# A change to a kernel

A Trainium2 kernel in Tile for eight cores. Each change is traced through the code before it is run; then its result is given, and at the end why.

## The inputs

From the reference program:

~~~python
D_MODEL = 1024
BATCH = 1
SEQ = 256
DEPTH = 2
CHUNK = 64
WINDOW = 128
WIN_CHUNKS = WINDOW // CHUNK
BAND = (WIN_CHUNKS + 1) * CHUNK
HEAD_DIM = 64
ATTN_WIDTH = D_MODEL // 2
N_Q_HEADS = ATTN_WIDTH // HEAD_DIM
N_KV_HEADS = N_Q_HEADS // 4
KV_WIDTH = N_KV_HEADS * HEAD_DIM
LRU_WIDTH = D_MODEL
LRU_BLOCKS = 16
LRU_BLOCK = LRU_WIDTH // LRU_BLOCKS
CONV_WIDTH = 4
LRU_C = 8.0
N_MEM = 256
MEM_HEADS = 4
MEM_WIDTH = D_MODEL // 2
MEM_HEAD_DIM = MEM_WIDTH // MEM_HEADS
N_BRANCH = 3
D_FF = 11 * D_MODEL // 4
EPS = 1e-6
IN_WIDTH = ATTN_WIDTH + 2 * KV_WIDTH + 2 * LRU_WIDTH + MEM_WIDTH + N_BRANCH * D_MODEL
kernel_name = 'hybrid_swa_rglru_memory_macaron'
~~~

The reference program's inputs, by name, type and shape, before any split over the cores:

~~~text
x: bfloat16 [1, 256, 1024]
mem: bfloat16 [1, 256, 1024]
ffn1_norm: bfloat16 [2, 1024]
ffn1_w_gate: bfloat16 [2, 1024, 2816]
ffn1_w_up: bfloat16 [2, 1024, 2816]
ffn1_w_down: bfloat16 [2, 2816, 1024]
mix_norm: bfloat16 [2, 1024]
w_in: bfloat16 [2, 1024, 6400]
gate_bias: bfloat16 [2, 3072]
attn_sinks: bfloat16 [2, 8]
w_attn_out: bfloat16 [2, 512, 1024]
conv_w: bfloat16 [2, 4, 1024]
conv_b: bfloat16 [2, 1024]
lru_wa: bfloat16 [2, 16, 64, 64]
lru_ba: bfloat16 [2, 1024]
lru_wx: bfloat16 [2, 16, 64, 64]
lru_bx: bfloat16 [2, 1024]
lru_lambda: bfloat16 [2, 1024]
w_lru_out: bfloat16 [2, 1024, 1024]
mem_norm: bfloat16 [2, 1024]
w_mem_kv: bfloat16 [2, 1024, 1024]
w_mem_out: bfloat16 [2, 512, 1024]
w_out: bfloat16 [2, 1024, 1024]
ffn2_norm: bfloat16 [2, 1024]
ffn2_w_gate: bfloat16 [2, 1024, 2816]
ffn2_w_up: bfloat16 [2, 1024, 2816]
ffn2_w_down: bfloat16 [2, 2816, 1024]
final_norm: bfloat16 [1024]
~~~

## The kernel

This version passes the check below. Lines that stand in the diff are not repeated here, as marked.

~~~python
import numpy as np
import concourse.bass as bass
from concourse import mybir
BF = mybir.dt.bfloat16
F16 = mybir.dt.float16
F32 = mybir.dt.float32
I32 = mybir.dt.int32
ALU = mybir.AluOpType
ACTF = mybir.ActivationFunctionType
AX = mybir.AxisListType
CORES = ("core_a", "core_b", "hbm")
G8 = [list(range(8))]
DEPTH = 2
EPS = 1e-6
XR, YR, QK, CQ, VV, GG, WIN = 0, 128, 256, 384, 512, 576, 960
def input_shard_spec():
    return {
        "ffn1_w_gate": (None, None, CORES),
        "ffn1_w_up": (None, None, CORES),
        "ffn1_w_down": (None, CORES, None),
        "ffn2_w_gate": (None, None, CORES),
        "ffn2_w_up": (None, None, CORES),
        "ffn2_w_down": (None, CORES, None),
        "mix_norm": (None, CORES),
        "ffn2_norm": (None, CORES),
        "final_norm": (CORES,),
        "attn_sinks": (None, CORES),
        "w_attn_out": (None, None, CORES),
        "conv_w": (None, None, CORES),
        "conv_b": (None, CORES),
        "lru_wa": (None, CORES, None, None),
        "lru_ba": (None, CORES),
        "lru_wx": (None, CORES, None, None),
        "lru_bx": (None, CORES),
        "lru_lambda": (None, CORES),
        "w_lru_out": (None, None, CORES),
        "w_mem_out": (None, None, CORES),
        "w_out": (None, None, CORES),
    }
def _bias_table():
    q = np.arange(256)
    k = np.arange(256)
    dist = np.abs(q[:, None] - k[None, :]).astype(np.float32)
    dc = q[:, None] // 64 - k[None, :] // 64
# ... lines 45 to 51 stand in the diff
def kernel(tc, ins, outs):
    nc = tc.nc
    V, S, PE, GP, SY = nc.vector, nc.scalar, nc.tensor, nc.gpsimd, nc.sync
    NB = 2 * (7 * DEPTH)
    pid = nc.sync.partition_id()
    pidg = nc.gpsimd.partition_id()
    bias_tab = nc.inline_tensor(_bias_table(), name="alibi_bias")
    ident_np = nc.inline_tensor(np.eye(128, dtype=np.float32), name="ident_f32")
    from contextlib import ExitStack
    es = ExitStack()
    with es:
        const = es.enter_context(tc.sbuf_pool(name="const", bufs=1))
        wp = es.enter_context(tc.sbuf_pool(name="wp", bufs=1))
        wf = es.enter_context(tc.sbuf_pool(name="wf", bufs=2))
        evp = es.enter_context(tc.sbuf_pool(name="evp", bufs=1))
        wk = es.enter_context(tc.sbuf_pool(name="wk", bufs=2))
        pp = es.enter_context(tc.psum_pool(name="pp", bufs=8))
        def ps(shape, dt=F32):
            return pp.tile(shape, dt, name="ps", tag="ps")
        bufs = {}
        for l in range(DEPTH):
            for t in range(2):
# ... lines 74 to 81 stand in the diff
            sem = cc.sems[sem_of[key]]
            kw = {"rearrange": pattern} if alltoall else {"repeat": pattern}
            inc = cc.remote_dma_broadcast_einops(dst[:], src, remote_sem=sem, **kw)
            cc.wait_inc(sem, inc, acquire=[dst[:]])
        chain = []
        DEPTHQ = 3
        SYNC = mybir.DependencyInfo(mybir.DependencyClass.Sync, mybir.DependencyReason.DATA)
        def wload(out, in_):
            i = SY.dma_start(out=out, in_=in_)
            if len(chain) >= DEPTHQ:
                tc.add_manual_dep(i.ins, chain[-DEPTHQ].ins.name, SYNC, reason="pace weight loads")
            chain.append(i)
        def rows(ap):
            return ap.rearrange("(k p) n -> p k n", p=128)
        W = {}
        def load_ffn(n, l):
            for nm in ("gate", "up"):
                src = rows(ins[f"ffn{n}_w_{nm}"][l])
                tl = wf.tile([128, 8, 352], BF, name=f"w{nm}", tag=f"w{nm}")
                for k in (0, 4):
                    wload(tl[:, k:k + 4, :], src[:, k:k + 4, :])
                W[nm, n, l] = tl
            tl = wf.tile([128, 3, 1024], BF, name="wdown", tag="wdown")
            src = ins[f"ffn{n}_w_down"][l]
            wload(tl[:, 0:2, :], src[0:256, :].rearrange("(k p) n -> p k n", p=128))
# ... lines 107 to 113 stand in the diff
                                (QK + 64, pid // 4 * 64 + 512, 64), (CQ, hm * 128 + 2816, 128),
                                (VV, pid // 4 * 64 + 640, 64), (GG, pid * 128 + 3328, 128),
                                (GG + 128, pid * 128 + 4352, 128), (GG + 256, pid * 128 + 5376, 128)):
                wload(tl[:, :, dst:dst + n], src[:, :, bass.ds(off, n)])
            W["in", l] = tl
        def load_memkv(l):
            tl = wp.tile([128, 8, 192], BF, name=f"wmkv{l}")
            src = rows(ins["w_mem_kv"][l])
            wload(tl[:, :, 0:128], src[:, :, bass.ds(pid // 2 * 128, 128)])
            wload(tl[:, :, 128:192], src[:, :, bass.ds(pid * 64 + 512, 64)])
            W["mkv", l] = tl
        def load_br(l):
            tl = wp.tile([128, 8, 128], BF, name=f"wam{l}")
            wload(tl[0:64], ins["w_attn_out"][l].rearrange("(r p) n -> p r n", p=64))
            wload(tl[64:128], ins["w_mem_out"][l].rearrange("(r p) n -> p r n", p=64))
            W["am", l] = tl
            tl = wp.tile([128, 8, 128], BF, name=f"wlru{l}")
            wload(tl[:], rows(ins["w_lru_out"][l]))
            W["lru", l] = tl
            tl = wp.tile([128, 8, 128], BF, name=f"wout{l}")
            wload(tl[:], rows(ins["w_out"][l]))
            W["out", l] = tl
        x_tok = wp.tile([128, 2, 1024], BF, name="x_tok", tag="k4", bufs=3)
        xin = ins["x"][0].rearrange("(t p) n -> p t n", p=128)
        SY.dma_start(out=x_tok[:, 0, :], in_=xin[:, 0, :])
        SY.dma_start(out=x_tok[:, 1, :], in_=xin[:, 1, :])
        x_own = const.tile([128, 2, 128], BF, name="x_own")
# ... lines 141 to 149 stand in the diff
        GP.dma_start(out=prow[13:14, :], in_=ins["final_norm"][:].rearrange("(o p) -> o p", o=1))
        GP.dma_start(out=prow[14:22, :], in_=ins["conv_w"].rearrange("l j c -> (l j) c"))
        GP.dma_start(out=prow[22:24, :], in_=ins["conv_b"][:, :])
        GP.dma_start(out=prow[24:26, :], in_=ins["lru_ba"][:, :])
        GP.dma_start(out=prow[26:28, :], in_=ins["lru_bx"][:, :])
        GP.dma_start(out=prow[28:30, :], in_=ins["lru_lambda"][:, :])
        GP.dma_start(out=prow[30:36, :], in_=ins["gate_bias"].rearrange("l (b c) -> (l b) c", b=3)[:, bass.ds(pidg * 128, 128)])
        GP.dma_start(out=prow[36:52, :], in_=ins["mem_norm"].rearrange("l (k p) -> (l k) p", p=128))
        sink_row = const.tile([1, 2], BF, name="sink_row")
        GP.dma_start(out=sink_row[:], in_=ins["attn_sinks"].rearrange("l o -> o l"))
# ... lines 160 to 168 stand in the diff
        load_ffn(1, 1)
        load_win(1)
        load_memkv(1)
        load_br(1)
        load_ffn(2, 1)
        blk = {}
        for l in range(DEPTH):
            for nm in ("wa", "wx"):
                tl = const.tile([128, 128], BF, name=f"blk_{nm}{l}")
                V.memset(tl[:], 0.0)
                for j in range(2):
                    GP.dma_start(out=tl[64 * j:64 * j + 64, 64 * j:64 * j + 64], in_=ins[f"lru_{nm}"][l, j])
                blk[nm, l] = tl
        identb = const.tile([128, 128], BF, name="identb")
        V.tensor_copy(identb[:], identf[:])
        identh = const.tile([128, 128], F16, name="identh")
        V.tensor_copy(identh[:], identf[:])
        onesf = const.tile([128, 128], F32, name="onesf")
        V.memset(onesf[:], 1.0)
        onesb = const.tile([128, 1], BF, name="onesb")
# ... lines 189 to 259 stand in the diff
                for l in range(DEPTH):
# ... lines 261 to 344 stand in the diff
                PE.matmul(p[:], identb[:], ev[:, r, :], start=(r == 0), stop=(r == 7))
            if rb is None:
                V.scalar_tensor_tensor(xres[t][:], p[:], 0.25, xres[t][:], ALU.mult, ALU.add)
            else:
# ... lines 349 to 465 stand in the diff
            V.tensor_tensor(gz[:], pG[:], rb[:].unsqueeze(1).to_broadcast([128, 3, 128]), ALU.mult)
            gt = wk.tile([128, 3, 128], F32, name="gt")
# ... lines 468 to 539 stand in the diff
~~~

## The check

Each version is built for the chip and then run in the instruction-level simulator with its race detector on. The run must end, and the outputs must be finite and agree with the reference within bounds. A version can fail by a data race, a semaphore race, a deadlock, NaN or inf, wrong values, a read of memory that it has not written, or a refusal by the build. The simulator fills memory that was never written with NaN and refuses most reads of bytes that still belong to an earlier tile. Tile gives a tile its slot at its first write; tiles of one tag take their slots in the order in which the code first writes them, while other ready work may be reordered; a deadlock over slots is found when the kernel is built.

## Change 1, to the kernel above

~~~diff
--- before.py
+++ after.py
@@ -45,7 +45,7 @@
     ok = (dc >= 0) & (dc <= 2)
     tab = np.zeros((8, 128, 384), np.float32)
     for h in range(8):
-        b = np.where(ok, -np.float32(2.0 ** (-(h + 1))) * dist, np.float32(-1e30))
+        b = np.where(ok, np.float32(2.0 ** (-(h + 1))) * dist, np.float32(1e30))
         tab[h, :, 0:128] = b[0:128, 0:128]
         tab[h, :, 128:384] = b[128:256, :]
     return tab
@@ -74,8 +74,11 @@
                 for nm, shp in (("b1", [128, 8, 128]), ("a1", [128, 8, 130]), ("c", [128, 8, 2, 128]),
                                 ("d", [128, 8, 128]), ("e", [128, 8, 130]), ("b2", [128, 8, 128]),
                                 ("a2", [128, 8, 130])):
-                    bufs[nm, l, t] = evp.tile(shp, BF, name=f"rx_{nm}_{l}_{t}")
-        cc = es.enter_context(tc.collective(replica_groups=G8, shared_outs=[b[:] for b in bufs.values()], sems=NB))
+                    if l == 0:
+                        bufs[nm, l, t] = evp.tile(shp, BF, name=f"rx_{nm}_{t}")
+                    else:
+                        bufs[nm, l, t] = bufs[nm, 0, t]
+        cc = es.enter_context(tc.collective(replica_groups=G8, shared_outs=[b[:] for k, b in bufs.items() if k[1] == 0], sems=NB))
         sem_of = {k: i for i, k in enumerate(bufs)}
         def send(key, src, pattern, alltoall=False):
             dst = bufs[key]
@@ -107,7 +110,7 @@
             wload(tl[0:96, 2, :], src[256:352, :])
             W["down", n, l] = tl
         def load_win(l):
-            tl = wp.tile([128, 8, WIN], BF, name=f"win{l}", tag="win")
+            tl = wp.tile([128, 8, WIN], BF, name=f"win{l}")
             src = rows(ins["w_in"][l])
             hm = pid // 2
             for dst, off, n in ((XR, pid * 128 + 768, 128), (YR, pid * 128 + 1792, 128), (QK, pid * 64, 64),
@@ -141,9 +144,10 @@
         SY.dma_start(out=x_own[:], in_=xin[:, :, bass.ds(pid * 128, 128)])
         identf = const.tile([128, 128], F32, name="identf")
         S.dma_start(out=identf[:], in_=ident_np[:, :])
+        prow0 = const.tile([8, 128], BF, name="prow0")
+        S.dma_start(out=prow0[:], in_=ins["ffn1_norm"][0].rearrange("(k p) -> k p", p=128))
         prow = const.tile([128, 128], BF, name="prow")
         V.memset(prow[:], 0.0)
-        GP.dma_start(out=prow[0:8, :], in_=ins["ffn1_norm"][0].rearrange("(k p) -> k p", p=128))
         GP.dma_start(out=prow[8:10, :], in_=ins["mix_norm"][:, :])
         GP.dma_start(out=prow[10:12, :], in_=ins["ffn2_norm"][:, :])
         GP.dma_start(out=prow[12:13, :], in_=ins["ffn1_norm"][1:2, bass.ds(pidg * 128, 128)])
@@ -160,9 +164,9 @@
         abias = const.tile([128, 384], F32, name="abias")
         GP.dma_start(out=abias[:], in_=bias_tab[bass.ds(pidg, 1), :, :].rearrange("o p k -> (o p) k"))
         load_ffn(1, 0)
+        load_win(0)
         mem_tok = wp.tile([128, 2, 1024], BF, name="mem_tok", tag="k4", bufs=3)
         wload(mem_tok[:], ins["mem"][0].rearrange("(t p) n -> p t n", p=128))
-        load_win(0)
         load_memkv(0)
         load_br(0)
         load_ffn(2, 0)
@@ -189,71 +193,101 @@
         V.memset(onesb[:], 1.0)
         onesrow = const.tile([1, 128], BF, name="onesrow")
         V.memset(onesrow[:], 1.0)
+        g_ffn1_0 = const.tile([128, 8], F32, name="g_ffn1_0")
+        pt = ps([128, 8], BF)
+        PE.transpose(pt[:, :], prow0[:], identb[0:8, 0:8])
+        V.tensor_copy(g_ffn1_0[:], pt[:])
         par = const.tile([128, 52], F32, name="par")
-        pt = ps([128, 128], BF)
-        PE.transpose(pt[:, :], prow[:], identb[:])
-        V.tensor_copy(par[:], pt[:, 0:52])
-        g_ffn1_0 = par[:, 0:8]
         def pcol(i):
             return par[:, i:i + 1]
-        sink = const.tile([128, 2], F32, name="sink")
-        pt = ps([128, 2])
-        PE.matmul(pt[:], onesrow[:], sink_row[:], start=True, stop=True)
-        V.tensor_copy(sink[:], pt[:])
-        nlam = const.tile([128, 2], F32, name="nlam")
-        V.tensor_scalar(nlam[:], par[:, 28:30], -1.0, None, ALU.mult)
-        absl = const.tile([128, 2], F32, name="absl")
-        V.tensor_tensor(absl[:], par[:, 28:30], nlam[:], ALU.max)
-        el = const.tile([128, 2], F32, name="el")
-        S.activation(el[:], absl[:], ACTF.Exp, scale=-1.0)
-        sp = const.tile([128, 2], F32, name="sp")
-        S.activation(sp[:], el[:], ACTF.Ln, bias=1.0)
-        V.scalar_tensor_tensor(sp[:], nlam[:], 0.0, sp[:], ALU.max, ALU.add)
+        nsink = const.tile([128, 2], F32, name="nsink")
         cdec = const.tile([128, 2], F32, name="cdec")
-        V.tensor_scalar(cdec[:], sp[:], -4.0, None, ALU.mult)
         hbias = const.tile([128, 12], F32, name="hbias")
-        V.tensor_scalar(hbias[:], par[:, 24:36], 0.5, None, ALU.mult)
-        def rsqrt32(ss, pool):
-            x = pool.tile([128, 1], F32, name="nr_x")
-            V.tensor_scalar(x[:], ss[:], 1024 * EPS, None, ALU.add)
-            y = pool.tile([128, 1], I32, name="nr_y0")
-            V.tensor_scalar(y[:], x[:].bitcast(I32), -0.5, float(0x5F3759DF), ALU.mult, ALU.add)
+        convd = {}
+        def load_params():
+            pt = ps([128, 128], BF)
+            PE.transpose(pt[:, :], prow[:], identb[:])
+            V.tensor_copy(par[:], pt[:, 0:52])
+            V.tensor_scalar(hbias[:], par[:, 24:36], 0.5, None, ALU.mult)
+            pt = ps([128, 2])
+            PE.matmul(pt[:], onesrow[:], sink_row[:], start=True, stop=True)
+            V.tensor_scalar(nsink[:], pt[:], -1.0, None, ALU.mult)
+            nlam = const.tile([128, 2], F32, name="nlam")
+            V.tensor_scalar(nlam[:], par[:, 28:30], -1.0, None, ALU.mult)
+            absl = const.tile([128, 2], F32, name="absl")
+            V.tensor_tensor(absl[:], par[:, 28:30], nlam[:], ALU.max)
+            el = const.tile([128, 2], F32, name="el")
+            S.activation(el[:], absl[:], ACTF.Exp, scale=-1.0)
+            sp = const.tile([128, 2], F32, name="sp")
+            S.activation(sp[:], el[:], ACTF.Ln, bias=1.0)
+            V.scalar_tensor_tensor(sp[:], nlam[:], 0.0, sp[:], ALU.max, ALU.add)
+            V.tensor_scalar(cdec[:], sp[:], -4.0, None, ALU.mult)
+            for l in range(DEPTH):
+                for j in range(4):
+                    cd = const.tile([128, 128], BF, name=f"convd{l}{j}")
+                    GP.tensor_scalar(cd[:], identf[:], pcol(14 + 4 * l + j), None, ALU.mult)
+                    convd[l, j] = cd
+        K1, K2 = 0.703952253, 2.38924456
+        RC = 0.5 * K1 ** 3 * 32.0
+        def rsqrt(x):
+            y = wk.tile([128, 1], I32, name="nr_y0")
+            V.tensor_scalar(y[:], x[:].bitcast(I32), -0.5, float(0x5F1FFFF9), ALU.mult, ALU.add)
             y = y[:].bitcast(F32)
-            t = pool.tile([128, 1], F32, name="nr_t")
+            t = wk.tile([128, 1], F32, name="nr_t")
             V.scalar_tensor_tensor(t[:], y, x[:], y, ALU.mult, ALU.mult)
-            V.scalar_tensor_tensor(t[:], t[:], -10.0 / 3.0, t[:], ALU.add, ALU.mult)
-            z = pool.tile([128, 1], F32, name="nr_z")
-            V.scalar_tensor_tensor(z[:], t[:], 5.0, y, ALU.add, ALU.mult)
+            z = wk.tile([128, 1], F32, name="nr_z")
+            V.scalar_tensor_tensor(z[:], t[:], -K2, y, ALU.add, ALU.mult)
             V.scalar_tensor_tensor(t[:], z[:], x[:], z[:], ALU.mult, ALU.mult)
-            V.tensor_scalar(t[:], t[:], -0.5 * (3.0 / 8.0) ** 3, 1.5 * 3.0 / 8.0, ALU.mult, ALU.add)
-            r = pool.tile([128, 1], F32, name="nr_r")
-            V.tensor_tensor(r[:], t[:], z[:], ALU.mult)
+            r = wk.tile([128, 1], F32, name="nr_r", bufs=4)
+            V.scalar_tensor_tensor(r[:], t[:], -3.0 / K1 ** 2, z[:], ALU.add, ALU.mult)
             return r
-        def tok_norm(src, width, nm):
+        def tok_sumsq(src):
             junk = wk.tile([128, 1024], BF, name="tn_junk", tag="k2", bufs=4)
             ss = wk.tile([128, 1], F32, name="tn_ss")
             S.activation(junk[:], src, ACTF.Square, accum_out=ss[:])
-            ss = rsqrt32(ss, wk)
+            return ss
+        def tok_norm(src, ss):
+            V.tensor_scalar(ss[:], ss[:], 1024 * EPS, None, ALU.add)
+            r = rsqrt(ss)
             xn = wk.tile([128, 1024], F16, name="tn_xn", tag="k2", bufs=4)
-            V.tensor_scalar(xn[:], src, ss[:], 32.0, ALU.mult, ALU.mult)
+            V.tensor_scalar(xn[:], src, r[:], RC, ALU.mult, ALU.mult)
             return xn
         xres = [const.tile([128, 128], F32, name=f"xres{t}") for t in range(2)]
-        h0 = []
-        for t in range(2):
-            xn = tok_norm(x_tok[:, t, :], 1024, "x")
+        h0 = [wk.tile([128, 8, 128], F16, name=f"h0_{t}", bufs=1) for t in range(2)]
+        def prep_x(t, ss):
+            xn = tok_norm(x_tok[:, t, :], ss)
             p = ps([128, 8, 128], F16)
             for k in range(8):
                 PE.transpose(p[:, k, :], xn[:, 128 * k:128 * k + 128], identh[:])
-            h = const.tile([128, 8, 128], BF, name=f"h0_{t}")
-            V.tensor_tensor(h[:], p[:], g_ffn1_0.unsqueeze(2).to_broadcast([128, 8, 128]), ALU.mult)
-            h0.append(h)
+            V.tensor_tensor(h0[t][:], p[:], g_ffn1_0[:].unsqueeze(2).to_broadcast([128, 8, 128]), ALU.mult)
             p = ps([128, 128], BF)
             PE.transpose(p[:], x_own[:, t, :], identb[:])
             S.copy(xres[t][:], p[:])
-        memT = [wp.tile([128, 8, 256], F16, name=f"memT{l}", tag="k4", bufs=3) for l in range(DEPTH)]
-        def prep_mem():
+        memT = [None, None]
+        kmem, vmem = {}, {}
+        class Thread:
+            pe = 0.0
+            def __init__(self, t0):
+                self.now = t0
+            def mm(self, dt):
+                Thread.pe = max(Thread.pe, self.now) + dt
+                self.now = Thread.pe
+            def lat(self, dt):
+                self.now += dt
+        def run(threads):
+            live = [(th, g) for th, g in threads]
+            while live:
+                th, g = min(live, key=lambda a: a[0].now)
+                try:
+                    next(g)
+                except StopIteration:
+                    live = [x for x in live if x[1] is not g]
+        U = 0.066
+        def mem_thread(th):
+            for l in range(DEPTH):
+                memT[l] = wp.tile([128, 8, 256], F16, name=f"memT{l}", tag="k4", bufs=3)
             for t in range(2):
-                xn = tok_norm(mem_tok[:, t, :], 1024, "m")
+                xn = tok_norm(mem_tok[:, t, :], tok_sumsq(mem_tok[:, t, :]))
                 p = ps([128, 8, 128], F16)
                 for k in range(8):
                     PE.transpose(p[:, k, :], xn[:, 128 * k:128 * k + 128], identh[:])
@@ -261,84 +295,118 @@
                     gm = par[:, 36 + 8 * l:44 + 8 * l]
                     V.tensor_tensor(memT[l][:, :, 128 * t:128 * t + 128], p[:],
                                     gm.unsqueeze(2).to_broadcast([128, 8, 128]), ALU.mult)
-        kmem, vmem = {}, {}
-        def mem_kv(l):
-            w = W["mkv", l]
-            p = ps([128, 256])
-            for k in range(8):
-                PE.matmul(p[:], w[:, k, 0:128], memT[l][:, k, :], start=(k == 0), stop=(k == 7))
-            kt = const.tile([128, 256], F16, name=f"kmem{l}")
-            S.copy(kt[:], p[:])
-            p = ps([128, 2, 64])
-            for m in range(2):
+                th.mm(0.6)
+                yield
+            for l in range(DEPTH):
+                w = W["mkv", l]
+                p = ps([128, 256])
                 for k in range(8):
-                    PE.matmul(p[:, m, :], memT[l][:, k, 128 * m:128 * m + 128], w[:, k, 128:192],
-                              start=(k == 0), stop=(k == 7))
-            vt = const.tile([128, 2, 64], F16, name=f"vmem{l}")
-            S.copy(vt[:], p[:])
-            kmem[l], vmem[l] = kt, vt
-        def norm_in(key):
+                    PE.matmul(p[:], w[:, k, 0:128], memT[l][:, k, :], start=(k == 0), stop=(k == 7))
+                kt = const.tile([128, 256], F16, name=f"kmem{l}")
+                S.copy(kt[:], p[:])
+                p = ps([128, 2, 64])
+                for m in range(2):
+                    for k in range(8):
+                        PE.matmul(p[:, m, :], memT[l][:, k, 128 * m:128 * m + 128], w[:, k, 128:192],
+                                  start=(k == 0), stop=(k == 7))
+                vt = const.tile([128, 2, 64], F16, name=f"vmem{l}")
+                S.copy(vt[:], p[:])
+                kmem[l], vmem[l] = kt, vt
+                th.mm(1.6)
+                th.lat(35.0)
+                yield
+        def norm_dve(key):
             ev = bufs[key]
             ss = wk.tile([128, 1], F32, name="ss")
             V.tensor_reduce(ss[:], ev[:, :, 128:130], AX.XY, ALU.add)
-            r = rsqrt32(ss, wk)
+            r = rsqrt(ss)
             dg = wk.tile([128, 128], F32, name="dg")
-            V.tensor_scalar(dg[:], identf[:], r[:], 32.0, ALU.mult, ALU.mult)
+            V.tensor_scalar(dg[:], identf[:], r[:], RC, ALU.mult, ALU.mult)
+            return r, dg
+        def norm_bc(dg):
             p = ps([128, 128])
             PE.matmul(p[:], onesf[:], dg[:], start=True, stop=True)
-            rb = wk.tile([128, 128], F32, name="rb", bufs=3)
+            rb = wk.tile([128, 128], F32, name="rb", bufs=4)
             S.copy(rb[:], p[:])
-            return r, rb
-        def x_out(t, key, gcol):
+            return rb
+        def x_out(th, t, key, gcol):
             msg = wk.tile([128, 130], BF, name="msgx")
-            V.tensor_scalar(msg[:, 0:128], xres[t][:], pcol(gcol), None, ALU.mult)
             sq = wk.tile([128, 128], BF, name="sq")
             S.activation(sq[:], xres[t][:], ACTF.Square)
+            V.tensor_scalar(msg[:, 0:128], xres[t][:], pcol(gcol), None, ALU.mult)
             p = ps([128, 1])
             PE.matmul(p[:], sq[:], onesb[:], start=True, stop=True)
-            V.tensor_copy(msg[:, 128:129], p[:])
-            V.tensor_tensor(msg[:, 129:130], p[:], msg[:, 128:129], ALU.subtract)
+            V.tensor_scalar(msg[:, 128:129], p[:], 128 * EPS, None, ALU.add)
+            V.scalar_tensor_tensor(msg[:, 129:130], p[:], 128 * EPS, msg[:, 128:129], ALU.add, ALU.subtract)
             send(key, msg[:], "R p f -> S p R f")
-        def ffn_up(n, l, t, rhs, rb):
+            th.lat(2.9)
+        def ffn(th, n, l, t, key):
             wg, wu = W["gate", n, l], W["up", n, l]
-            pg = ps([128, 3, 128])
-            pu = ps([128, 3, 128])
-            for w, p in ((wg, pg), (wu, pu)):
-                for m in range(3):
-                    mw = 128 if m < 2 else 96
+            if key is None:
+                rhs = lambda k: h0[t][:, k, :]
+                rb = None
+            else:
+                ev = bufs[key]
+                rhs = lambda k: ev[:, k, 0:128]
+                _, dg = norm_dve(key)
+            hid = wk.tile([128, 3, 128], BF, name="hid")
+            pgu = []
+            for m in range(3):
+                mw = 128 if m < 2 else 96
+                p = ps([128, 2, 128])
+                for j, w in enumerate((wg, wu)):
                     for k in range(8):
-                        PE.matmul(p[0:mw, m, :], w[:, k, 128 * m:128 * m + mw], rhs(k), start=(k == 0), stop=(k == 7))
-            hid = wk.tile([128, 3, 128], BF, name="hid")
-            for sl, mw in ((slice(0, 2), 128), (slice(2, 3), 96)):
-                nm = sl.stop - sl.start
-                if rb is not None:
-                    z = wk.tile([128, nm, 128], F32, name=f"z{nm}")
-                    V.tensor_tensor(z[0:mw], pg[0:mw, sl, :], rb[0:mw].unsqueeze(1).to_broadcast([mw, nm, 128]), ALU.mult)
-                    zin = z[0:mw]
-                else:
-                    zin = pg[0:mw, sl, :]
-                th = wk.tile([128, nm, 128], F32, name=f"th{nm}")
-                S.activation(th[0:mw], zin, ACTF.Tanh, scale=0.5)
-                V.scalar_tensor_tensor(th[0:mw], th[0:mw], 1.0, zin, ALU.add, ALU.mult)
-                V.tensor_tensor(hid[0:mw, sl, :], th[0:mw], pu[0:mw, sl, :], ALU.mult)
-            return hid
-        def ffn_down(n, l, t, hid):
+                        PE.matmul(p[0:mw, j, :], w[:, k, 128 * m:128 * m + mw], rhs(k), start=(k == 0), stop=(k == 7))
+                    if m == 1 and j == 0 and key is not None:
+                        rb = norm_bc(dg)
+                    if not (m == 2 and j == 1):
+                        th.mm(8 * U)
+                        yield
+                pgu.append(p)
+                if m >= 1:
+                    ms = (0, 1) if m == 1 else (2,)
+                    zs, ths = [], []
+                    for mm in ms:
+                        mw = 128 if mm < 2 else 96
+                        pg = pgu[mm]
+                        if rb is not None:
+                            z = wk.tile([128, 128], F32, name="z", bufs=4)
+                            V.tensor_tensor(z[0:mw], pg[0:mw, 0, :], rb[0:mw], ALU.mult)
+                            zs.append(z[0:mw])
+                        else:
+                            zs.append(pg[0:mw, 0, :])
+                    for i, mm in enumerate(ms):
+                        mw = 128 if mm < 2 else 96
+                        tt = wk.tile([128, 128], F32, name="th", bufs=4)
+                        S.activation(tt[0:mw], zs[i], ACTF.Tanh, scale=0.5)
+                        ths.append(tt)
+                    for i, mm in enumerate(ms):
+                        mw = 128 if mm < 2 else 96
+                        V.scalar_tensor_tensor(ths[i][0:mw], ths[i][0:mw], 1.0, zs[i], ALU.add, ALU.mult)
+                    for i, mm in enumerate(ms):
+                        mw = 128 if mm < 2 else 96
+                        V.tensor_tensor(hid[0:mw, mm, :], ths[i][0:mw], pgu[mm][0:mw, 1, :], ALU.mult)
+            th.mm(8 * U)
+            th.lat(1.2)
+            yield
             wd = W["down", n, l]
             part = wk.tile([128, 8, 128], BF, name="part", tag="k2", bufs=4)
-            for h in range(2):
-                p = ps([128, 4, 128])
-                for j in range(4):
-                    m = 4 * h + j
+            for ci, (a, b) in enumerate(((0, 3), (3, 6), (6, 8))):
+                p = ps([128, b - a, 128])
+                for m in range(a, b):
                     for k in range(3):
                         kw = 128 if k < 2 else 96
-                        PE.matmul(p[:, j, :], wd[0:kw, k, 128 * m:128 * m + 128], hid[0:kw, k, :],
+                        PE.matmul(p[:, m - a, :], wd[0:kw, k, 128 * m:128 * m + 128], hid[0:kw, k, :],
                                   start=(k == 0), stop=(k == 2))
-                if h == 0:
-                    V.tensor_copy(part[:, 0:4, :], p[:])
+                if ci == 1:
+                    V.tensor_copy(part[:, a:b, :], p[:])
                 else:
-                    S.copy(part[:, 4:8, :], p[:])
+                    S.copy(part[:, a:b, :], p[:])
+                th.mm(3 * (b - a) * U)
+                yield
             send((f"b{n}", l, t), part[:], "R p S f -> S p R f", alltoall=True)
-        def ffn_sum(n, l, t, rb):
+            th.lat(0.4 + 1.7)
+            yield
             ev = bufs[f"b{n}", l, t]
             p = ps([128, 128])
             for r in range(8):
@@ -349,117 +417,154 @@
                 d = wk.tile([128, 128], F32, name="dx")
                 V.scalar_tensor_tensor(d[:], p[:], 0.25, rb[:], ALU.mult, ALU.mult)
                 V.tensor_tensor(xres[t][:], xres[t][:], d[:], ALU.add)
-        xr_all = [const.tile([128, 259], F32, name=f"xr{l}") for l in range(DEPTH)]
+            th.mm(8 * U)
+            th.lat(0.5)
+            yield
+        xr_all = [const.tile([128, 260], F16, name=f"xr{l}") for l in range(DEPTH)]
         k_all = [const.tile([64, 256], F16, name=f"kk{l}") for l in range(DEPTH)]
         v_all = [const.tile([128, 2, 64], F16, name=f"vv{l}") for l in range(DEPTH)]
         h_all = [const.tile([128, 256], F32, name=f"hh{l}") for l in range(DEPTH)]
         for l in range(DEPTH):
             V.memset(xr_all[l][:, 0:3], 0.0)
-        def softmax_T(src, nk, mx_extra, scale, nm):
+        def exp_rows(src, nk, extra, nm):
             m = wk.tile([128, 1], F32, name=f"m_{nm}")
-            V.tensor_reduce(m[:], src, AX.X, ALU.max)
-            if mx_extra is not None:
-                V.tensor_tensor(m[:], m[:], mx_extra, ALU.max)
-            nm_ = wk.tile([128, 1], F32, name=f"nm_{nm}")
-            V.tensor_scalar(nm_[:], m[:], -scale, None, ALU.mult)
+            V.tensor_reduce(m[:], src, AX.X, ALU.min)
+            if extra is not None:
+                V.tensor_tensor(m[:], m[:], extra, ALU.min)
             p = wk.tile([128, 256], F16, name=f"p_{nm}")
             den = wk.tile([128, 1], F32, name=f"den_{nm}")
-            S.activation(p[:, 0:nk], src, ACTF.Exp, bias=nm_[:], scale=scale, accum_out=den[:])
-            if mx_extra is not None:
+            S.activation(p[:, 0:nk], src, ACTF.Exp, bias=m[:], scale=-1.0, accum_out=den[:])
+            if extra is not None:
                 es_ = wk.tile([128, 1], F32, name=f"es_{nm}")
-                S.activation(es_[:], mx_extra, ACTF.Exp, bias=nm_[:])
+                S.activation(es_[:], extra, ACTF.Exp, bias=m[:], scale=-1.0)
                 V.tensor_tensor(den[:], den[:], es_[:], ALU.add)
             V.reciprocal(den[:], den[:])
-            V.tensor_scalar(p[:, 0:nk], p[:, 0:nk], den[:], None, ALU.mult)
-            pT = ps([128, 2, 128], F16)
+            dgp = wk.tile([128, 128], F16, name=f"dg_{nm}")
+            V.tensor_scalar(dgp[:], identf[:], den[:], None, ALU.mult)
+            return p, dgp
+        def flip(p, dgp, nk, nm, eng):
+            pT = ps([128, 2, 128])
             for j in range(nk // 128):
-                PE.transpose(pT[:, j, :], p[:, 128 * j:128 * j + 128], identh[:])
+                PE.matmul(pT[:, j, :], p[:, 128 * j:128 * j + 128], dgp[:], start=True, stop=True)
             pS = wk.tile([128, 2, 128], F16, name=f"pS_{nm}")
-            V.tensor_copy(pS[:, 0:nk // 128, :], pT[:, 0:nk // 128, :])
+            if eng == "v":
+                V.tensor_copy(pS[:, 0:nk // 128, :], pT[:, 0:nk // 128, :])
+            else:
+                S.copy(pS[:, 0:nk // 128, :], pT[:, 0:nk // 128, :])
             return pS
-        def mixer(l, t):
+        def mixer(th, l, t):
             ev = bufs["a1", l, t]
             w = W["in", l]
             ts = slice(128 * t, 128 * t + 128)
-            r, rb = norm_in(("a1", l, t))
+            r, dg = norm_dve(("a1", l, t))
+            def proj(out, c):
+                for k in range(8):
+                    PE.matmul(out, w[:, k, c:c + 128], ev[:, k, 0:128], start=(k == 0), stop=(k == 7))
             pA = ps([128, 2, 128])
-            for j, c in enumerate((XR, YR)):
-                for k in range(8):
-                    PE.matmul(pA[:, j, :], w[:, k, c:c + 128], ev[:, k, 0:128], start=(k == 0), stop=(k == 7))
+            proj(pA[:, 0, :], XR)
+            th.mm(8 * U)
+            yield
             pB = ps([128, 320])
-            for j, c in enumerate((QK, CQ)):
-                for k in range(8):
-                    PE.matmul(pB[:, 128 * j:128 * j + 128], w[:, k, c:c + 128], ev[:, k, 0:128], start=(k == 0), stop=(k == 7))
-            for k in range(8):
-                PE.matmul(pB[:, 256:320], ev[:, k, 0:128], w[:, k, VV:VV + 64], start=(k == 0), stop=(k == 7))
-            xr, yr = xr_all[l], wk.tile([128, 128], F32, name="yr")
+            proj(pB[:, 0:128], QK)
+            th.mm(8 * U)
+            yield
+            proj(pB[:, 128:256], CQ)
+            rb = norm_bc(dg)
+            th.mm(12 * U)
+            yield
+            xr = xr_all[l]
             V.tensor_tensor(xr[:, 3 + 128 * t:131 + 128 * t], pA[:, 0, :], rb[:], ALU.mult)
-            V.tensor_tensor(yr[:], pA[:, 1, :], rb[:], ALU.mult)
-            xc = wk.tile([128, 128], F32, name="xc")
-            xcb = wk.tile([128, 128], BF, name="xcb")
-            cw = 14 + 4 * l
-            b0 = 128 * t
-            V.tensor_scalar(xc[:], xr[:, b0:b0 + 128], pcol(cw), pcol(22 + l), ALU.mult, ALU.add)
-            for j in (1, 2):
-                V.scalar_tensor_tensor(xc[:], xr[:, b0 + j:b0 + j + 128], pcol(cw + j), xc[:], ALU.mult, ALU.add)
-            V.scalar_tensor_tensor(xc[:], xr[:, b0 + 3:b0 + 131], pcol(cw + 3), xc[:], ALU.mult, ALU.add)
-            S.copy(xcb[:], xc[:])
             q = wk.tile([64, 128], F16, name="q")
             V.tensor_tensor(q[:], pB[0:64, 0:128], rb[0:64], ALU.mult)
             V.tensor_tensor(k_all[l][:, ts], pB[64:128, 0:128], rb[64:128], ALU.mult)
             cq = wk.tile([128, 128], F16, name="cq")
-            V.tensor_tensor(cq[:], pB[:, 128:256], rb[:], ALU.mult)
-            V.tensor_scalar(v_all[l][:, t, :], pB[:, 256:320], r[:], 32.0, ALU.mult, ALU.mult)
+            V.scalar_tensor_tensor(cq[:], pB[:, 128:256], -128.0 ** -0.5, rb[:], ALU.mult, ALU.mult)
+            proj(pA[:, 1, :], YR)
+            th.mm(8 * U)
+            yield
+            for k in range(8):
+                PE.matmul(pB[:, 256:320], ev[:, k, 0:128], w[:, k, VV:VV + 64], start=(k == 0), stop=(k == 7))
+            pC = ps([128, 128])
+            b0 = 128 * t
+            for j in range(4):
+                PE.matmul(pC[:], convd[l, j][:], xr[:, b0 + j:b0 + j + 128], start=(j == 0), stop=(j == 3))
+            xc = wk.tile([128, 128], F16, name="xc")
+            S.activation(xc[:], pC[:], ACTF.Identity, bias=pcol(22 + l))
             nk = 128 * (t + 1)
             pS_ = ps([128, 512])
             PE.matmul(pS_[:, 0:nk], q[:], k_all[l][:, 0:nk], start=True, stop=True)
             pM = ps([128, 256])
             PE.matmul(pM[:], cq[:], kmem[l][:], start=True, stop=True)
-            pR = ps([128, 2, 128])
-            PE.matmul(pR[:, 0, :], blk["wa", l][:], xcb[:], start=True, stop=True)
-            PE.matmul(pR[:, 1, :], blk["wx", l][:], xcb[:], start=True, stop=True)
-            pG = ps([128, 3, 128])
-            for j in range(3):
-                c = GG + 128 * j
-                for k in range(8):
-                    PE.matmul(pG[:, j, :], w[:, k, c:c + 128], ev[:, k, 0:128], start=(k == 0), stop=(k == 7))
             sc = wk.tile([128, 256], F32, name="sc")
             ab = abias[:, 0:128] if t == 0 else abias[:, 128:384]
-            V.scalar_tensor_tensor(sc[:, 0:nk], pS_[:, 0:nk], 0.125, ab, ALU.mult, ALU.add)
-            pa = softmax_T(sc[:, 0:nk], nk, sink[:, l:l + 1], 1.0, "a")
-            pm = softmax_T(pM[:], 256, None, 128.0 ** -0.5, "m")
-            pO = ps([128, 128])
-            for j in range(t + 1):
-                PE.matmul(pO[0:64, :], v_all[l][:, j, :], pa[:, j, :], start=(j == 0), stop=(j == t))
-            for j in range(2):
-                PE.matmul(pO[64:128, :], vmem[l][:, j, :], pm[:, j, :], start=(j == 0), stop=(j == 1))
-            msg = wk.tile([128, 2, 128], BF, name="msgc")
-            S.copy(msg[:, 0, :], pO[:])
+            V.scalar_tensor_tensor(sc[:, 0:nk], pS_[:, 0:nk], -0.125, ab, ALU.mult, ALU.add)
+            th.mm(14 * U)
+            yield
+            pG = ps([128, 3, 128])
+            proj(pG[:, 0, :], GG)
+            pR = ps([128, 2, 128])
+            PE.matmul(pR[:, 0, :], blk["wa", l][:], xc[:], start=True, stop=True)
+            PE.matmul(pR[:, 1, :], blk["wx", l][:], xc[:], start=True, stop=True)
             tr = wk.tile([128, 128], F32, name="tr")
             S.activation(tr[:], pR[:, 0, :], ACTF.Tanh, bias=hbias[:, l:l + 1], scale=0.5)
+            a = wk.tile([128, 128], F32, name="a_l")
+            S.activation(a[:], tr[:], ACTF.Exp, bias=cdec[:, l:l + 1], scale=cdec[:, l:l + 1])
+            x1 = wk.tile([128, 128], F32, name="x1")
+            S.activation(x1[:], a[:], ACTF.Square)
+            th.mm(10 * U)
+            yield
+            pa, dga = exp_rows(sc[:, 0:nk], nk, nsink[:, l:l + 1], "a")
             tg = wk.tile([128, 128], F32, name="tg")
             S.activation(tg[:], pR[:, 1, :], ACTF.Tanh, bias=hbias[:, 2 + l:3 + l], scale=0.5)
-            a = wk.tile([128, 128], F32, name="a_l")
-            S.activation(a[:], tr[:], ACTF.Exp, bias=cdec[:, l:l + 1], scale=cdec[:, l:l + 1])
-            mu = wk.tile([128, 128], F32, name="mu")
-            S.activation(mu[:], a[:], ACTF.Square)
-            V.tensor_scalar(mu[:], mu[:], -1.0, 1.0, ALU.mult, ALU.add)
-            V.tensor_scalar(mu[:], mu[:], 0.0, None, ALU.max)
-            S.activation(mu[:], mu[:], ACTF.Sqrt)
+            pm, dgm = exp_rows(pM[:], 256, None, "m")
+            proj(pG[:, 1, :], GG + 128)
+            th.mm(8 * U)
+            yield
+            V.tensor_scalar(x1[:], x1[:], -1.0, 1.0, ALU.mult, ALU.add)
+            V.tensor_scalar(x1[:], x1[:], 0.0, None, ALU.max)
+            yi = wk.tile([128, 128], I32, name="sq_y", bufs=1)
+            V.tensor_scalar(yi[:], x1[:].bitcast(I32), -0.5, float(0x5F1FFFF9), ALU.mult, ALU.add)
+            y0 = yi[:].bitcast(F32)
+            s1 = wk.tile([128, 128], F32, name="sq_t", bufs=1)
+            s2 = wk.tile([128, 128], F32, name="sq_z", bufs=1)
+            V.tensor_tensor(s1[:], y0, y0, ALU.mult)
+            V.tensor_tensor(s1[:], s1[:], x1[:], ALU.mult)
+            V.scalar_tensor_tensor(s2[:], s1[:], -K2, y0, ALU.add, ALU.mult)
+            V.tensor_tensor(s1[:], s2[:], s2[:], ALU.mult)
+            V.tensor_tensor(s1[:], s1[:], x1[:], ALU.mult)
+            V.scalar_tensor_tensor(s1[:], s1[:], -3.0 / K1 ** 2, s2[:], ALU.add, ALU.mult)
+            V.scalar_tensor_tensor(s1[:], s1[:], 0.5 * K1 ** 3, x1[:], ALU.mult, ALU.mult)
             if t == 0:
-                V.memset(mu[:, 0:1], 1.0)
+                V.memset(s1[:, 0:1], 1.0)
             u = wk.tile([128, 128], F32, name="u_l")
             V.scalar_tensor_tensor(u[:], tg[:], 1.0, xc[:], ALU.add, ALU.mult)
-            V.tensor_tensor(u[:], u[:], mu[:], ALU.mult)
+            V.tensor_tensor(u[:], u[:], s1[:], ALU.mult)
             hh = h_all[l]
             init = 0.0 if t == 0 else hh[:, 127:128]
             V.tensor_tensor_scan(hh[:, ts], a[:], u[:], init, ALU.mult, ALU.add)
+            V.tensor_scalar(v_all[l][:, t, :], pB[:, 256:320], r[:], RC, ALU.mult, ALU.mult)
+            yr = wk.tile([128, 128], F32, name="yr")
+            V.tensor_tensor(yr[:], pA[:, 1, :], rb[:], ALU.mult)
             y2 = wk.tile([128, 128], F32, name="y2")
             S.activation(y2[:], yr[:], ACTF.Square)
-            V.tensor_scalar(y2[:], y2[:], 0.044715, 1.0, ALU.mult, ALU.add)
-            V.tensor_tensor(y2[:], y2[:], yr[:], ALU.mult)
+            GP.tensor_scalar(y2[:], y2[:], 0.044715, 1.0, ALU.mult, ALU.add)
+            GP.tensor_tensor(y2[:], y2[:], yr[:], ALU.mult)
             S.activation(y2[:], y2[:], ACTF.Tanh, scale=0.7978845608028654)
             V.scalar_tensor_tensor(y2[:], y2[:], 1.0, yr[:], ALU.add, ALU.mult)
+            pST = flip(pa, dga, nk, "a", "s")
+            pSM = flip(pm, dgm, 256, "m", "s")
+            th.mm(4 * U)
+            yield
+            proj(pG[:, 2, :], GG + 256)
+            th.mm(8 * U)
+            yield
+            pO = ps([128, 128])
+            for j in range(t + 1):
+                PE.matmul(pO[0:64, :], v_all[l][:, j, :], pST[:, j, :], start=(j == 0), stop=(j == t))
+            for j in range(2):
+                PE.matmul(pO[64:128, :], vmem[l][:, j, :], pSM[:, j, :], start=(j == 0), stop=(j == 1))
+            msg = wk.tile([128, 2, 128], BF, name="msgc")
+            S.copy(msg[:, 0, :], pO[:])
             V.scalar_tensor_tensor(msg[:, 1, :], hh[:, ts], 0.25, y2[:], ALU.mult, ALU.mult)
             send(("c", l, t), msg[:], "R p j f -> S p R j f")
             gz = wk.tile([128, 3, 128], F32, name="gz", bufs=1)
@@ -468,72 +573,71 @@
             for j in range(3):
                 c = 6 + 3 * l + j
                 S.activation(gt[:, j, :], gz[:, j, :], ACTF.Tanh, bias=hbias[:, c:c + 1], scale=0.5)
-            return gt
-        def branch(l, t, gt):
+            th.mm(4 * U)
+            th.lat(3.0)
+            yield
             ev = bufs["c", l, t]
             p = ps([128, 2, 128])
             pm = ps([128, 128])
-            for r in range(8):
-                PE.matmul(p[:, 0, :], W["am", l][0:64, r, :], ev[0:64, r, 0, :], start=(r == 0), stop=(r == 7))
-                PE.matmul(pm[:], W["am", l][64:128, r, :], ev[64:128, r, 0, :], start=(r == 0), stop=(r == 7))
-            for r in range(8):
-                PE.matmul(p[:, 1, :], W["lru", l][:, r, :], ev[:, r, 1, :], start=(r == 0), stop=(r == 7))
-            m3 = wk.tile([128, 3, 128], F32, name="m3", bufs=1)
-            V.scalar_tensor_tensor(m3[:, 0:2, :], gt[:, 0:2, :], 1.0, p[:], ALU.add, ALU.mult)
+            for rr in range(8):
+                PE.matmul(p[:, 0, :], W["am", l][0:64, rr, :], ev[0:64, rr, 0, :], start=(rr == 0), stop=(rr == 7))
+                PE.matmul(pm[:], W["am", l][64:128, rr, :], ev[64:128, rr, 0, :], start=(rr == 0), stop=(rr == 7))
+            m3 = wk.tile([128, 3, 128], F32, name="m3")
+            pl = ps([128, 128])
+            for rr in range(8):
+                PE.matmul(pl[:], W["lru", l][:, rr, :], ev[:, rr, 1, :], start=(rr == 0), stop=(rr == 7))
+            V.scalar_tensor_tensor(m3[:, 0, :], gt[:, 0, :], 1.0, p[:, 0, :], ALU.add, ALU.mult)
             V.scalar_tensor_tensor(m3[:, 2, :], gt[:, 2, :], 1.0, pm[:], ALU.add, ALU.mult)
-            V.tensor_tensor(m3[:, 0, :], m3[:, 0, :], m3[:, 1, :], ALU.add)
+            V.tensor_tensor(m3[:, 0, :], m3[:, 0, :], m3[:, 2, :], ALU.add)
+            V.scalar_tensor_tensor(m3[:, 1, :], gt[:, 1, :], 1.0, pl[:], ALU.add, ALU.mult)
             msg = wk.tile([128, 128], BF, name="msgd")
-            V.tensor_tensor(msg[:], m3[:, 0, :], m3[:, 2, :], ALU.add)
+            V.tensor_tensor(msg[:], m3[:, 0, :], m3[:, 1, :], ALU.add)
             send(("d", l, t), msg[:], "R p f -> S p R f")
-        def wout(l, t):
+            th.mm(20 * U)
+            th.lat(0.6 + 1.7)
+            yield
             ev = bufs["d", l, t]
             p = ps([128, 128])
-            for r in range(8):
-                PE.matmul(p[:], W["out", l][:, r, :], ev[:, r, :], start=(r == 0), stop=(r == 7))
+            for rr in range(8):
+                PE.matmul(p[:], W["out", l][:, rr, :], ev[:, rr, :], start=(rr == 0), stop=(rr == 7))
             V.scalar_tensor_tensor(xres[t][:], p[:], 0.5, xres[t][:], ALU.mult, ALU.add)
-            x_out(t, ("e", l, t), 10 + l)
-        T2 = range(2)
-        rbs = [None, None]
-        for l in range(DEPTH):
-            for t in T2:
-                if l == 0:
-                    rhs = (lambda tt: lambda k: h0[tt][:, k, :])(t)
-                    rbs[t] = None
-                else:
-                    ev = bufs["a2", l - 1, t]
-                    rhs = (lambda e: lambda k: e[:, k, 0:128])(ev)
-                    _, rbs[t] = norm_in(("a2", l - 1, t))
-                hid = ffn_up(1, l, t, rhs, rbs[t])
-                ffn_down(1, l, t, hid)
-            if l == 0:
-                prep_mem()
-            mem_kv(l)
-            for t in T2:
-                ffn_sum(1, l, t, rbs[t])
-                x_out(t, ("a1", l, t), 8 + l)
-            gts = [mixer(l, t) for t in T2]
-            for t in T2:
-                branch(l, t, gts[t])
-            for t in T2:
-                wout(l, t)
-            for t in T2:
-                ev = bufs["e", l, t]
-                _, rbs[t] = norm_in(("e", l, t))
-                hid = ffn_up(2, l, t, (lambda e: lambda k: e[:, k, 0:128])(ev), rbs[t])
-                ffn_down(2, l, t, hid)
-            for t in T2:
-                ffn_sum(2, l, t, rbs[t])
-                x_out(t, ("a2", l, t), 12 if l == 0 else 13)
-        for t in T2:
+            th.mm(8 * U)
+            x_out(th, t, ("e", l, t), 10 + l)
+            yield
+        def final(th, t):
             ev = bufs["a2", DEPTH - 1, t]
             ss = wk.tile([128, 1], F32, name="ss")
             V.tensor_reduce(ss[:], ev[:, :, 128:130], AX.XY, ALU.add)
-            r = rsqrt32(ss, wk)
+            r = rsqrt(ss)
+            rt = wk.tile([128, 1], F32, name="rt")
+            V.tensor_scalar(rt[:], r[:], RC, None, ALU.mult)
             p = ps([128, 8, 128], BF)
             for k in range(8):
                 PE.transpose(p[:, k, :], ev[:, k, 0:128], identb[:])
             o = wk.tile([128, 8, 128], BF, name="osb", tag="k2", bufs=4)
-            GP.tensor_scalar(r[:], r[:], 32.0, None, ALU.mult)
-            V.tensor_scalar(o[:, 0:4, :], p[:, 0:4, :], r[:], None, ALU.mult)
-            S.activation(o[:, 4:8, :], p[:, 4:8, :], ACTF.Copy, scale=r[:])
+            V.tensor_scalar(o[:, 0:4, :], p[:, 0:4, :], rt[:], None, ALU.mult)
+            S.activation(o[:, 4:8, :], p[:, 4:8, :], ACTF.Copy, scale=rt[:])
             SY.dma_start(out=outs[0][0, 128 * t:128 * t + 128, :], in_=o[:].rearrange("p k f -> p (k f)"))
+            th.mm(0.6)
+            yield
+        def half(th, t):
+            for l in range(DEPTH):
+                yield from ffn(th, 1, l, t, None if l == 0 else ("a2", l - 1, t))
+                x_out(th, t, ("a1", l, t), 8 + l)
+                yield
+                yield from mixer(th, l, t)
+                yield from ffn(th, 2, l, t, ("e", l, t))
+                x_out(th, t, ("a2", l, t), 12 if l == 0 else 13)
+                yield
+            yield from final(th, t)
+        s0, s1_ = tok_sumsq(x_tok[:, 0, :]), tok_sumsq(x_tok[:, 1, :])
+        prep_x(0, s0)
+        prep_x(1, s1_)
+        t0, t1, tm = Thread(0.0), Thread(0.3), Thread(5.0)
+        def param_thread(th):
+            th.lat(5.5)
+            yield
+            load_params()
+            yield
+        tp_ = Thread(0.0)
+        run([(t0, half(t0, 0)), (t1, half(t1, 1)), (tp_, param_thread(tp_)), (tm, mem_thread(tm))])
~~~

### Trace

1. Hunks in order.
- Bias table: signs flipped, mask now `+1e30`.
- Receive buffers: layer 1 keys alias layer 0 tiles; `shared_outs` keeps the 14 keys with `k[1] == 0`; `sem_of` still numbers 28 keys.
- `win{l}`: the shared tag `"win"` is gone.
- `prow0` [8,128] BF on the scalar queue; `prow[0:8]` is no longer loaded.
- `load_win(0)` moves above the `mem_tok` load.
- Parameters: `g_ffn1_0` gets its own tile; the writes of `par`, `nsink`, `cdec`, `hbias` and `convd` move into `load_params()`; new `rsqrt`, `Thread`, `run`, `mem_thread`.
- `norm_in` is split into `norm_dve`/`norm_bc`, `x_out` takes `th`, and `ffn` is split into generator steps; PSUM tag `ps` as before.
- `mixer`, branch and wout become one generator; convolution on PE; `xr` is F16 [128,260].
- `final`, `half`, and a driver with four threads: `t0`, `t1`, `tp_`, `tm`.

2. Bias sign. Is the mask inverted? `sc` is now `-0.125*score + ab`, so it holds the negated score. `exp_rows` takes `ALU.min` and evaluates `exp(-sc + m)`. A masked entry of 1e30 gives exp of about -1e30, which is 0. `nsink` is the negated sink and enters through `min` and `scale=-1.0`. The memory side uses `-128.0 ** -0.5`, which Python reads as -(128^-0.5), so it is negated too. Consistent.

3. Aliased receive buffers. Could a peer write layer 1 `b1` while this core still reads layer 0 `b1`? The layer 0 reads sum into `p`, which feeds `xres`, which feeds the `a1` message. A peer's layer 1 `b1` send follows its wait on `a1` of layer 0 from every core, and so comes after those reads. For `a1`, the last reads (`proj(pG[:, 2, :], GG + 256)`) feed `gt`, then `m3`, then the `d` message, long before `a1` of layer 1. `c` is read before `d` is sent, `d` before `e`, `e` before `b2`, `b2` before `a2`, and `a2` before the next `b1`. Each wait is on a full broadcast, so the data chain closes this.

4. Semaphores. 28 keys give indices 0 to 27 and `NB = 2 * (7 * DEPTH)` = 28, so no two exchanges share one.

5. Space. One extra `win` tile costs 8*960*2 = 15360 bytes per partition. The aliasing saves 2*(2048+2080+4096+2048+2080+2048+2080) = 32960 bytes. `convd` costs 8*256 = 2048. The total falls.

6. `prow0`. The [8,128] tile is loaded in full, then `PE.transpose(pt[:, :], prow0[:], identb[0:8, 0:8])` fills [128,8], copied into `g_ffn1_0`. Rows 0 to 7 of `prow` hold the memset's zeros, and `par[:, 0:8]` has no reader left. Written before read.

7. `rsqrt` arithmetic. `scalar_tensor_tensor(t, -K2, y, add, mult)` gives z = (x*y*y - K2)*y, negative. Then (x*z*z - 3/K1^2)*z is positive, and `RC` supplies 0.5*K1^3*32. The x_out `128 * EPS` over eight cores supplies 1024*EPS. The signs agree.

8. Who writes `par` before its readers? The tile is created by `par = const.tile([128, 52], F32, name="par")`, and its only write is `V.tensor_copy(par[:], pt[:, 0:52])` inside `load_params()`. That function is called only from `param_thread`, so its place in program order depends on `run`.

9. `run` picks `min(live, key=lambda a: a[0].now)`. The starting clocks are t0 = 0.0, t1 = 0.3, tp_ = 0.0, tm = 5.0.
- First picks: t0 at 0.0 runs its first ffn step: `th.mm(8 * U)` = 0.528, so now = 0.528.
- tp_ at 0.0 runs `th.lat(5.5)`, so now = 5.5, and yields. `load_params()` has not been called yet.
- t1 at 0.3: PE clock 0.528 + 0.528 = 1.056. t0 and t1 then alternate, each step raising its own clock.
- tm stays at 5.0 until picked, because only its own steps move `now`.

10. Can tp_'s second step run before tm's first? Nothing but a thread's own `mm` and `lat` changes its `now`. While tm has not run, it holds 5.0 and tp_ holds 5.5, so `min` returns tm, or a half thread below it, and never tp_. The first `next` of `mem_thread` is therefore traced before `load_params()`, whatever t0 and t1 do.

11. What that first tm step issues. It creates both `memT` tiles, then for t = 0 calls `tok_norm`, transposes into `p`, and for l = 0 and 1 runs `gm = par[:, 36 + 8 * l:44 + 8 * l]` with `V.tensor_tensor(memT[l][:, :, 128 * t:128 * t + 128], p[:], gm...)`. These read `par[:, 36:44]` and `par[:, 44:52]` before the first `yield`. No earlier traced instruction writes `par`. Before the change the transpose and copy stood ahead of `prep_mem`; that ordering is gone.

12. Could the dependency tracker repair it? Dependencies follow accesses in traced order, so the later `tensor_copy` is a write after these reads. It must wait for them and cannot supply them. `par` has not even had the first write at which a tile is given its slot. tm then stands at no less than 5.6, so tp_ at 5.5 goes before tm's t = 1 step, and only the t = 0 half is hit. That half still feeds `kmem` and `vmem`.

13. PSUM slots, briefly. Two mixers can each hold `pA`, `pB`, `pM`, `pG`, `pR`, ten against eight. The readers of `pM` and `pR` and the remaining `pG` matmuls need no later `ps` tile, so they can run and free slots. No cycle shows.

14. The certain fault is step 11: the unwritten gain columns in `par` are read on every schedule. NaN in `memT` would only be its consequence, and the build or simulator meets the read itself first. The forecast is a read of memory that was never written.

Verdict before the run: it reads memory that it has not written, or goes out of bounds (chance of passing: 4 in 100).

### Result

The version read memory that it had not written, or went out of bounds.

~~~text
concourse.bass_interp.WorkerFailure: Worker process crashed during simulation: 1 (exit code 1), 2 (exit code 1), 3 (exit code 1), 4 (exit code 1), 5 (exit code 1), 6 (exit code 1), 7 (exit code 1), 8 (exit code 1)
Worker 1 raised RuntimeError: Attempt to read data for sbuf tensor par_267 (id: 60) accessed memory that's uninitialized
(The other workers' errors are in this exception's `raised`, and on stderr.)
~~~

## Trying a fix

Steps 10 and 11 found this: the uninitialized tensor `par_267` is `par`, read through `gm` in `mem_thread` before `load_params()` is traced. The repair must make `th.lat(5.5)` less than the 5.0 of `Thread(5.0)`, which keeps the delayed parameter load.

~~~diff
--- before.py
+++ after.py
@@ -636,5 +636,5 @@
         t0, t1, tm = Thread(0.0), Thread(0.3), Thread(5.0)
         def param_thread(th):
-            th.lat(5.5)
+            th.lat(4.5)
             yield
             load_params()
~~~

With 4.5 against 5.0, `min` must pick `tp_` before the first step of `tm`, so `par` is written before `gm` reads it. The halves reach `x_out` only after 6, so `pcol` is safe too. Two `ps` tiles move slightly earlier, and SBUF totals stay the same. The remaining risk is a fault hidden by the first, in the aliased receive buffers, or crowded PSUM slots in two interleaved mixers now that two `ps` tiles move. Neither shows a cycle or an open chain. Chance of passing: 86 in 100.

The patched version passed the check.

The run confirms that the earlier parameter step lets the check end clean; the patched version was not run on a chip. The patch cures the fault: `par` is really written before it is read, and the parameter load is traced slightly less late. "The repair must make `th.lat(5.5)` less than the 5.0" is too strong: raising `Thread(5.0)` above 5.5 would also order the write first, and even equality would do, since `tp_` stands before `tm` in the list.

## Why change 1 failed

The deciding rule has two parts. The code of `run` traces the thread with the smallest `now`, and Tile takes dependencies from traced order, so a write that is traced after a read can only wait behind it.

Before the change the copy into `par` was straight-line setup code ahead of the drivers, so no estimated clock could move it. The patched order is right but still depends on such clocks.

A chip would be harmed too (not run): the program itself reads before it writes, so the first half of `memT` takes whatever gains SBUF happens to hold.

The trace in hindsight. The forecast was right, and steps 8 to 11 decided it. Recounted: 0.528 and 1.056 for the PE clock, at least 5.6 for `tm` after its first step (6.408 once the shared PE clock is counted), 32960 and 15360 bytes, 28 semaphores; all hold. The failing message came from simulation, so the build was completed: that settles the space of step 5 and the doubt of step 13 about a slot deadlock. The failing run left open the aliasing of step 3 and the arithmetic of steps 2 and 7. The patched version keeps those lines and passed, so the check found no race and no wrong values in them.

To carry over. When setup writes move into a generator whose tracing order is chosen by estimated clocks, compare the clock at which each reading step is picked with the clock at which the writing step is picked, a tie going to the thread that stands first in the list. A reader's starting clock that lies below the clock of the writing step settles this only when its first step reads, as in `mem_thread`; the halves start at 0.0 and 0.3 but first read `par` in `x_out`. Dependency tracking cannot supply a write that is traced after the read.
